# A change to a kernel

A Trainium2 kernel in raw Bass. Each change is traced through the code before it is run; then its result is given, and at the end why.

## The inputs

From the reference program:

~~~python
D_MODEL = 1024
BATCH = 1
SEQ = 512
DEPTH = 2
GRID_W = 64
CTX_LEN = 256
N_MIXERS = 2
RET_HEADS = 4
RET_QK_DIM = D_MODEL // RET_HEADS
RET_V_DIM = 2 * D_MODEL // RET_HEADS
RET_CHUNK = 128
ROPE_BASE = 10000.0
NA_HEADS = 16
NA_HEAD_DIM = D_MODEL // NA_HEADS
NA_MAX_KH = 8
NA_KW = 16
FFN_DIM = 2816
CONV_W = 3
NORM_EPS = 1e-6
kernel_name = "hybrid_retention_natten_convffn_dit"
_drawn_inputs = setup_inputs
def setup_inputs(seed: int = 0) -> dict:
    key = jax.random.key(seed)
    ks = jax.random.split(key, 24)
    f32 = jnp.float32
    n_ret = (DEPTH + 1) // 2
    n_na = DEPTH // 2
    kh = min(NA_MAX_KH, SEQ // GRID_W)
    nrm = lambda k, shape, fan_in: jax.random.normal(k, shape, f32) * fan_in ** -0.5
    hk = RET_HEADS * RET_QK_DIM
    hv = RET_HEADS * RET_V_DIM
    dlog0 = jnp.asarray(np.log(-np.log(1.0 - 2.0 ** (-5.0 - np.arange(RET_HEADS)))).astype(np.float32))
    return {
        "x": jax.random.normal(ks[0], (BATCH, SEQ, D_MODEL), f32),
        "c": jax.random.normal(ks[1], (BATCH, D_MODEL), f32),
        "ctx": jax.random.normal(ks[2], (BATCH, CTX_LEN, D_MODEL), f32),
        "c_ctx": jax.random.normal(ks[3], (D_MODEL,), f32),
        "ada_w": nrm(ks[4], (DEPTH, D_MODEL, 6 * D_MODEL), D_MODEL),
        "ada_b": 0.02 * jax.random.normal(ks[5], (DEPTH, 6 * D_MODEL), f32),
        "norm1_w": 1.0 + 0.02 * jax.random.normal(ks[6], (DEPTH, D_MODEL), f32),
        "norm2_w": 1.0 + 0.02 * jax.random.normal(ks[7], (DEPTH, D_MODEL), f32),
        "ret_w_in": nrm(ks[8], (n_ret, D_MODEL, 2 * hk + 2 * hv), D_MODEL),
        "ret_decay_fwd": dlog0[None] + 0.01 * jax.random.normal(ks[9], (n_ret, RET_HEADS), f32),
        "ret_decay_bwd": dlog0[None] + 0.01 * jax.random.normal(ks[10], (n_ret, RET_HEADS), f32),
        "ret_w_out": nrm(ks[11], (n_ret, hv, D_MODEL), hv),
        "na_w_qkv": nrm(ks[12], (n_na, D_MODEL, 3 * D_MODEL), D_MODEL),
        "na_rpb": 0.02 * jax.random.normal(ks[13], (n_na, NA_HEADS, 2 * kh - 1, 2 * NA_KW - 1), f32),
        "na_w_out": nrm(ks[14], (n_na, D_MODEL, D_MODEL), D_MODEL),
        "ffn_w_up": nrm(ks[15], (DEPTH, D_MODEL, 2 * FFN_DIM), D_MODEL),
        "ffn_conv_w": nrm(ks[16], (DEPTH, CONV_W, 2 * FFN_DIM), CONV_W),
        "ffn_conv_b": 0.02 * jax.random.normal(ks[17], (DEPTH, 2 * FFN_DIM), f32),
        "ffn_w_down": nrm(ks[18], (DEPTH, FFN_DIM, D_MODEL), FFN_DIM),
        "final_norm_w": 1.0 + 0.02 * jax.random.normal(ks[19], (D_MODEL,), f32),
    }
def setup_inputs(seed=0):
    import zlib
    import numpy as np
    out = dict(_drawn_inputs(seed))
    spreads = {}
    factors = {'norm1_w': 2.852,
     'norm2_w': 3.109,
     'na_rpb': 49.229,
     'ffn_conv_b': 3.662,
     'final_norm_w': 7.915}
    for name, (base, spread) in spreads.items():
        noise = np.random.default_rng([zlib.crc32(name.encode()), seed]).standard_normal(out[name].shape)
        drawn = base * np.exp(spread * noise) if base else spread * noise
        out[name] = __import__('jax').numpy.asarray(drawn.astype(out[name].dtype))
    for name, factor in factors.items():
        out[name] = (out[name] * factor).astype(out[name].dtype)
    return out
~~~

## The kernel

This version passes the check below. Parts that the changes do not touch are left out, as marked.

~~~python
from contextlib import ExitStack, contextmanager
import numpy as np
import concourse.bass as bass
from concourse import mybir
F32 = mybir.dt.float32
F32R = mybir.dt.float32r
ALU = mybir.AluOpType
ACT = mybir.ActivationFunctionType
P = 128
D = 1024
KC = D // P
LAT, CTX = 512, 256
TOK = LAT + CTX
ROWS, COLS = LAT // 64, 64
EPS = 1e-6
RH, RQK, RV = 4, 256, 512
VC = RV // P
TT = TOK // P
NH, ND, NKW = 16, 64, 16
NP = NH // 2
QB = 4
# ... lines 22 to 27 left out
PARTS = ((0, LAT, 0), (LAT, CTX, 1))
# ... lines 29 to 39 left out
    def up(self, k=1):
        self.n += k
        return self.now()
# ... lines 43 to 45 left out
def turns(eng, trips, steps):
    was = [(t, t.base, t.n) for t, _ in steps]
    with eng.Fori(0, trips) as i:
        for t, k in steps:
            t.base, t.n = eng.snap(i * k + t.now()), 0
        yield i
        left = [(j, t.n, k) for j, (t, k) in enumerate(steps) if t.n != k]
        assert not left, f"tallies (index, made, promised): {left}"
    for (t, base, n), (_, k) in zip(was, steps):
        t.base, t.n = base, n + trips * k
class AccLine:
    def __init__(self):
        self.full, self.taken, self.turn = Tally(), (Tally(), Tally()), 0
    def next(self, counted=True):
        i = self.turn
        self.turn = 1 - i
        full = self.full.up() if counted else None
        began = self.taken[i].began()
        before = self.taken[i].now()
        return i, full, (before if began else None), self.taken[i].up()
    def next_at(self, i):
        turn, self.turn = self.turn, i
        got = self.next()
        self.turn = turn
        return got
    def steps_at(self, tiles0, tiles1):
        return [(self.full, tiles0 + tiles1), (self.taken[0], tiles0), (self.taken[1], tiles1)]
    def steps(self, tiles, extra0=0):
        assert tiles % 2 == 0
        return [(self.full, tiles + extra0), (self.taken[0], tiles // 2 + extra0), (self.taken[1], tiles // 2)]
def backbone(nc, x_in, weights, ada_first, ada, cond_rows, small_in, bias_in, masks_in, park, out):
    ctx = ExitStack()
    with ctx:
        def sem(name):
            return ctx.enter_context(nc.semaphore(name))
        def sb(name, shape, dt=F32, stack=ctx):
            return stack.enter_context(nc.sbuf_tensor(name, shape, dt))
# ... lines 83 to 86 left out
        h_hi = sb("h_hi", [P, KC, TOK], F32R)
        h_lo = sb("h_lo", [P, KC, TOK], F32R)
# ... lines 89 to 92 left out
        mod = sb("mod", [P, 2, 48, 2])
# ... lines 94 to 97 left out
        ss = sb("ss", [P, TOK])
        S = [sb(f"scratch{i}", [P, 1024 if i == 3 else 896]) for i in range(4)]
# ... lines 100 to 133 left out
        with ExitStack() as stage:
# ... lines 135 to 137 left out
            nk_hi = sb("nk_hi", [P, 2, TOK], F32R, stage)
            nk_lo = sb("nk_lo", [P, 2, TOK], F32R, stage)
# ... lines 140 to 143 left out
            no_hi = sb("no_hi", [P, NP, LAT], F32R, stage)
            no_lo = sb("no_lo", [P, NP, LAT], F32R, stage)
            top = sb("top", [P, 2, 8], stack=stage)
        acc = [ctx.enter_context(nc.psum_tensor(f"acc{i}", [P, 2 * LAT], F32)) for i in range(2)]
        o_ps = ctx.enter_context(nc.psum_tensor("o_ps", [P, VC, LAT], F32))
        side = [o_ps[:, 2 * i:2 * i + 2, :].rearrange("p a t -> p (a t)") for i in range(2)]
        acc_full = sem("acc_full")
        acc_taken = [sem("acc_taken0"), sem("acc_taken1")]
        const_in, x_loaded, masks_loaded = sem("const_in"), sem("x_loaded"), sem("masks_loaded")
        raw_in = [sem("raw_in0"), sem("raw_in1")]
        hi_split, lo_split = sem("hi_split"), sem("lo_split")
        ada_start_in = [sem(f"ada_start_in{i}") for i in range(4)]
        rows_in, ada_in, ada_used, ada_started = sem("rows_in"), sem("ada_in"), sem("ada_used"), sem("ada_started")
        side_full, side_taken = sem("side_full"), [sem("side_taken0"), sem("side_taken1")]
        set_up = sem("set_up")
        cond_done = sem("cond_done")
        vec_step = sem("vec_step")
        sq_done, sq_added = sem("sq_done"), sem("sq_added")
        norm_t, h_hi_done, h_lo_done = sem("norm_t"), sem("h_hi_done"), sem("h_lo_done")
        dist_ready, decay_exp = sem("dist_ready"), sem("decay_exp")
        v_hi_done = sem("v_hi_done")
        rope_done, qk_hi_done = sem("rope_done"), sem("qk_hi_done")
        p_hi_done, p_lo_done, pv_done, o_taken = sem("p_hi_done"), sem("p_lo_done"), sem("pv_done"), sem("o_taken")
        gate_mul, gate_hi, gate_lo = sem("gate_mul"), sem("gate_hi"), sem("gate_lo")
        conv_done, silu_done, act_mul = sem("conv_done"), sem("silu_done"), sem("act_mul")
        act_hi_done, act_lo_done = sem("act_hi_done"), sem("act_lo_done")
        rel_in, bias_done, parked, x_back = sem("rel_in"), sem("bias_done"), sem("parked"), sem("x_back")
        n_hi_done = sem("n_hi_done")
        s_full, s_taken, max_done, exp_done = sem("s_full"), sem("s_taken"), sem("max_done"), sem("exp_done")
        prob_done, pt_hi_done = sem("prob_done"), sem("pt_hi_done")
        npv_done, no_taken = sem("npv_done"), sem("no_taken")
        q_full, q_taken = sem("q_full"), sem("q_taken")
        x_ready, x_out = sem("x_ready"), sem("x_out")
        SCORES = [(LAT + P * j, LAT, CTX, near, 384 - P * j, 4 + j) for j in range(2)]
        SCORES += [(P * j, 0, LAT, near, 384 - P * j, j) for j in range(4)]
        SCORES += [(LAT + P * j, 0, LAT, far, P - P * j, 4 + j) for j in range(2)]
        HEAD_CHUNKS = 12
        HEAD_TILES = 4 + 4 + 8 + 4
        HEAD_SIDE = 4
        block = ctx.enter_context(nc.Block())
        @block.sync
        def _(sp):
# ... lines 186 to 195 left out
            with sp.Fori(1, CHUNKS // 2) as i:
                for slot in range(2):
                    sp.wait_ge(lo_split, i * 2 + (slot - 1))
                    sp.dma_start(raw[slot][:, :], weights[bass.ds(i * 2 + slot, 1), :, :].rearrange("a p n -> p (a n)"))\
# ... lines 200 to 205 left out
        def _(pool):
# ... lines 207 to 210 left out
            with pool.Fori(1, 80) as i:
                pool.wait_ge(ada_used, i)
                pool.dma_start(ada_raw[:, :], ada[bass.ds(i, 1), :, :].rearrange("a p n -> p (a n)")).then_inc(ada_in, 16)
# ... lines 214 to 220 left out
            pool.dma_start(park, x[:, :, 0:LAT]).then_inc(parked, 16)
            rels, biases, taken = Tally(), Tally(), Tally()
            def load_rel(c, hh):
                pool.dma_start(rel[hh][:, :], bias_in[bass.ds(c * 2 + hh, 1), :, :].rearrange("a p n -> p (a n)"))\
                    .then_inc(rel_in, 16)
            def make_bias(hh):
                for m, (lo, n) in enumerate(((64, 192), (0, 256), (0, 192))):
                    nc.gpsimd.tensor_tensor(bias[hh][:, m, 0:n], rel[hh][:, lo:lo + n], masks[:, m, lo:lo + n], ALU.add)\
                        .then_inc(bias_done, 1)
# ... lines 230 to 233 left out
            pool.wait_ge(set_up, 2 + len(zeros))
            pool.wait_ge(rel_in, rels.up(32))
            make_bias(0)
            make_bias(1)
            with turns(pool, NP - 1, [(rels, 32), (biases, 6), (taken, 8)]) as c:
                pool.wait_ge(bias_done, biases.now())
                load_rel(c + 1, 0)
                load_rel(c + 1, 1)
                pool.wait_ge(rel_in, rels.up(32))
                for hh in range(2):
                    pool.wait_ge(s_taken, taken.up(4) + 1)
# ... lines 245 to 251 stand in the diff
            chunk = Tally()
            squares_added, h_split, p_split, o_left, gates_split, act_split = Tally(), Tally(), Tally(), Tally(), Tally(), Tally()
            slot, opened, value_tiles = [0], [None], {}
            def open_acc(counted=True):
                i, _, before, after = A.next(counted)
                if before is not None:
                    pe.wait_ge(acc_taken[i], before)
                opened[0] = (i, after)
                return acc[i]
            def open_side(got):
                i, _, before, after = got
                if before is not None:
                    pe.wait_ge(side_taken[i], before)
                return side[i]
            def next_chunk():
                pe.wait_ge(lo_split, chunk.up())
                i = slot[0]
                slot[0] = 1 - i
                return w_hi[i], w_lo[i]
            def product(tile, w, blocks, hi, lo, parts, ready=None):
                last = len(blocks) - 1
                for n, b in enumerate(blocks):
                    if ready is not None:
                        ready(n)
                    for m, (wt, mv) in enumerate(((w[0], hi), (w[0], lo), (w[1], hi))):
                        for c0, cn, _ in parts:
                            mm = nc.tensor.matmul(tile[:, c0:c0 + cn], wt[:, b * P:(b + 1) * P], mv[:, n, c0:c0 + cn],
                                                  start=(n == 0 and m == 0), stop=(n == last and m == 2))
                mm.then_inc(acc_full, 1)
            def project(hi, lo, parts, ready=None):
                w = next_chunk()
                product(open_acc(), w, range(KC), hi, lo, parts, ready)
# ... lines 284 to 296 left out
            def ones_tile(n, parts, on_side=False):
                pe.wait_ge(sq_added, squares_added.up(n))
# ... lines 299 to 301 left out
                mm.then_inc(side_full if on_side else acc_full, 1)
# ... lines 303 to 326 left out
            def turn_values(vc):
                i, after = value_tiles[vc]
                pe.wait_ge(acc_taken[i], after)
# ... lines 330 to 333 left out
            def scores(i):
# ... lines 335 to 340 left out
                mm.then_inc(acc_full, 1)
# ... lines 342 to 351 left out
            def head_attention():
                split_done = [A.taken[i].now() for i in range(2)]
                project(h_hi, h_lo, PARTS)
                for i in range(2):
                    pe.wait_ge(acc_taken[i], split_done[i])
# ... lines 357 to 374 left out
            def out_projection():
                pe.wait_ge(gate_lo, gates_split.up(VC))
                hi = vg_hi[:, :].rearrange("p (k t) -> p k t", k=VC)
                lo = vg_lo[:, :].rearrange("p (k t) -> p k t", k=VC)
# ... lines 379 to 401 left out
            def block_scores(i):
                hh, a = divmod(i, QB)
                pe.wait_ge(s_taken, s_left.now() + max(i, 1))
                tile = o_ps[:, 1 + i % 2, :]
                q = nq[:, hh, a * P:(a + 1) * P]
                w0, wn = WIN[a][0] * ROWS, WIN[a][1] * ROWS
                for c0, k0, n in ((0, w0, wn), (wn, LAT, CTX)):
                    for m, nk in enumerate((nk_hi, nk_lo)):
                        mm = nc.tensor.matmul(tile[:, c0:c0 + n], q, nk[:, hh, k0:k0 + n], start=(m == 0), stop=(m == 1))
                mm.then_inc(s_full, 1)
            def turn_probs(i):
                a = i % QB
                pe.wait_ge(prob_done, probs_ready.up())
                tile = open_at(0)
                for t in range(TILES[a][1] + 2):
                    mm = nc.tensor.transpose(tile[:, t * P:(t + 1) * P], prob[a][:, t * P:(t + 1) * P], ident)
                mm.then_inc(acc_full, 1)
            def pair_values(hh):
                pe.wait_ge(acc_taken[0], A.taken[0].now())
                if hh == 0:
                    pe.wait_ge(no_taken, pairs_done.now() + 1)
                for n, t in enumerate((4, 5, 0, 1, 2, 3)):
                    a0, a1 = (0, QB) if t >= 4 else (max(0, t - 1), min(QB, t + 2))
                    for m, (vt, pt) in enumerate(((nv_hi, pt_hi), (nv_hi, pt_lo), (nv_lo, pt_hi))):
                        mm = nc.tensor.matmul(o_ps[:, 0, a0 * P:a1 * P], vt[:, t, hh, :], pt[:, t, a0 * P:a1 * P],
                                              start=(hh == 0 and n == 0 and m == 0),
                                              stop=(hh == 1 and n == 5 and m == 2))
                mm.then_inc(npv_done, 1)
            LATENT = PARTS[:1]
            def open_at(i):
                _, _, before, after = A.next_at(i)
                pe.wait_ge(acc_taken[i], before)
# ... lines 434 to 444 stand in the diff
                if n1 == KC:
# ... lines 446 to 457 stand in the diff
                    mm = nc.tensor.transpose(tile[:, t * P:(t + 1) * P], S[2][:, t * P:(t + 1) * P], ident)
                mm.then_inc(acc_full, 1)
            def pair(following):
                pe.wait_ge(acc_taken[1], A.taken[1].now())
                pe.wait_ge(q_taken, q_left.now())
                block_scores(0)
                block_scores(1)
# ... lines 465 to 476 stand in the diff
                        if i < 2:
                            part(v, 4 + 2 * i, 6 + 2 * i)
# ... lines 479 to 499 stand in the diff
            head_attention()
            steps = [(chunk, 16), (squares_added, VC), (p_split, 8), (o_left, 2), (gates_split, VC)]
            with turns(pe, RH - 1, A.steps(HEAD_TILES + 8) + B.steps(HEAD_SIDE, 1) + steps):
                head_front(None, False)
                head_attention()
            out_projection()
            ones_tile(KC, PARTS)
            ffn(PARTS)
            ones_tile(KC, PARTS)
            ready = h_ready(h_split.now())
            part(values_or_keys(), 0, KC, ready)
            part(values_or_keys(), 0, KC)
            part(queries(), 0, KC)
            pe.wait_ge(set_up, 10)
            turn_pair_values()
            pair(True)
            steps = [(chunk, 6), (s_left, 16), (probs_ready, 16), (pairs_done, 2), (q_left, 2)]
            with turns(pe, (NP - 2) // 2, A.steps_at(18, 4) + steps):
                for _ in range(2):
# ... lines 519 to 526 stand in the diff
            ffn(LATENT)
            ones_tile(KC, LATENT)
        @block.scalar
        def _(act):
            A, B = AccLine(), AccLine()
            raws, slot = [Tally(), Tally()], [0]
            squares_added, normed, dists, ropes, p_split, value_steps, o_left = (Tally() for _ in range(7))
            gated_chunks, gates_split, convs, products, decays = Tally(), Tally(), Tally(), Tally(), Tally()
            def split():
                i = slot[0]
                slot[0] = 1 - i
                act.wait_ge(raw_in[i], raws[i].up(16))
                nc.scalar.activation(w_hi[i][:, :], raw[i][:, :], ACT.Copy).then_inc(hi_split, 1)
            def wait_full():
                i, full, _, after = A.next()
                act.wait_ge(acc_full, full)
                return i, acc[i]
            def wait_after():
                i, full, _, after = A.next()
                act.wait_ge(acc_full, full)
                return i, after
            def wait_side(got):
                i, full, _, _ = got
                act.wait_ge(side_full, full)
                return i, side[i]
            def squares(src, n, width):
                for k in range(n):
                    if k >= 2:
                        act.wait_ge(sq_added, squares_added.now() + k - 1)
                    nc.scalar.activation(S[k % 2][:, 0:width], src[:, k, 0:width], ACT.Square).then_inc(sq_done, 1)
                squares_added.up(n)
            def root(n, width, on_side=False):
                i, tile = wait_side(B.next_at(0)) if on_side else wait_full()
                nc.scalar.activation(ss[:, 0:width], tile[:, 0:width], ACT.Sqrt, bias=EPS, scale=1.0 / n)\
                  .then_inc((side_taken if on_side else acc_taken)[i], 1)
            def x_final():
                act.wait_ge(acc_taken[0], A.taken[0].now())
                act.wait_ge(acc_taken[1], A.taken[1].now())
            def final_square(i, after, m0, j, width):
                act.wait_ge(acc_taken[i], after)
                act.wait_ge(sq_added, squares_added.up() - 2)
                xm = x[:, bass.ds(m0 + j, 1), 0:width].rearrange("p a t -> p (a t)")
                nc.scalar.activation(S[j % 2][:, 0:width], xm, ACT.Square)\
                  .then_inc(sq_done, 1)
            def norm(layer, shift, parts, rooted=False):
# ... lines 572 to 574 left out
                for k in range(KC):
                    act.wait_ge(norm_t, normed.up())
                    for c0, cn, c in parts:
                        ins = nc.scalar.activation(h_hi[:, k, c0:c0 + cn], S[2 + k % 2][:, c0:c0 + cn], ACT.Identity,
                                                   bias=mod[:, layer, shift + k, c:c + 1])
                    ins.then_inc(h_hi_done, 1)
            def take_value(vc):
                i, tile = wait_full()
                nc.scalar.activation(vo[:, vc, :], tile[:, 0:TOK], ACT.Copy).then_inc(acc_taken[i], 1)
# ... lines 584 to 589 left out
            def key_hi(j):
                i, tile = wait_full()
                nc.scalar.activation(qk_hi[:, j, LAT:TOK], tile[:, LAT:TOK], ACT.Copy).then_inc(qk_hi_done, 1)
                split()
                act.wait_ge(rope_done, ropes.up())
                nc.scalar.activation(qk_hi[:, j, 0:LAT], S[2][:, 0:LAT], ACT.Copy).then_inc(qk_hi_done, 1)
# ... lines 596 to 623 left out
            def gate(g, i, tile):
                nc.scalar.activation(S[2 + g % 2][:, 0:TOK], tile[:, 0:TOK], ACT.Silu).then_inc(acc_taken[i], 1)
                split()
            def head_attention():
# ... lines 628 to 630 left out
                act.wait_ge(acc_taken[1 - i], queries_taken)
# ... lines 632 to 649 left out
                def gated_hi(g):
                    act.wait_ge(gate_mul, gated_chunks.up())
                    nc.scalar.activation(vg_hi[:, g * TOK:(g + 1) * TOK], vo[:, g, :], ACT.Copy).then_inc(gate_hi, 1)
# ... lines 653 to 661 left out
            def ffn(layer, parts, ends):
                width = parts[-1][0] + parts[-1][1]
                for n, size in enumerate(GROUPS):
                    with turns(act, size, A.steps(2) + [(raws[0], 16), (raws[1], 16), (convs, 2), (products, 1)]) as f:
                        nc.scalar.activation(nothing[:, :], silu_c[:, 0, 0:1], ACT.Silu)
                        for j in range(2):
# ... lines 668 to 671 left out
                            for c0, cn, c in parts:
                                ins = nc.scalar.activation(u[j][:, c0 + c + 1:c0 + c + 1 + cn], tile[:, c0:c0 + cn], ACT.Copy)
                            ins.then_inc(acc_taken[i], 1)
# ... lines 675 to 679 left out
                        nc.scalar.activation(act_hi[:, bass.ds(f, 1), 0:width].rearrange("p a t -> p (a t)"),
                                             S[3][:, 0:width], ACT.Copy).then_inc(act_hi_done, 1)
                    last = n == len(GROUPS) - 1
                    pairs = 3 if ends and last else 4
                    with turns(act, pairs, A.steps(2) + [(raws[0], 16), (raws[1], 16), (squares_added, 2 * last)]) as i:
                        for m in range(2):
                            t, after = wait_after()
# ... lines 687 to 689 left out
                    if pairs == 3:
                        for m in range(2):
                            t, after = wait_after()
# ... lines 693 to 708 left out
            steps = [(raws[0], 128), (raws[1], 128), (squares_added, VC), (dists, 1), (decays, 4), (ropes, 4), (p_split, 8)]
# ... lines 710 to 713 left out
            for c in range(OUT_SLOTS):
                for m in range(2):
                    t, after = wait_after()
                    if m:
                        split()
                    final_square(t, after, 2 * c, m, TOK)
            x_final()
            norm(0, 24, PARTS)
            ffn(0, PARTS, False)
            x_final()
            norm(1, 0, PARTS)
            maxima, values_done, q_tiles = Tally(), Tally(), Tally()
            def wait_at(i):
                _, full, _, after = A.next_at(i)
                act.wait_ge(acc_full, full)
                return i, acc[i]
            def exps(i):
                hh, a = divmod(i, QB)
                wn = WIN[a][1] * ROWS
                c0 = WIN[a][0] * ROWS - TILES[a][0] * P
# ... lines 734 to 739 left out
            def probs_hi(i):
                a = i % QB
                t, tile = wait_at(0)
                if i == 4:
                    act.wait_ge(npv_done, values_done.now() + 1)
                t0, tn = TILES[a]
                nc.scalar.activation(pt_hi[:, t0:t0 + tn, a * P:(a + 1) * P],
                                     tile[:, 0:tn * P].rearrange("p (t q) -> p t q", q=P), ACT.Copy)
                nc.scalar.activation(pt_hi[:, 4:6, a * P:(a + 1) * P],
                                     tile[:, tn * P:(tn + 2) * P].rearrange("p (t q) -> p t q", q=P), ACT.Copy)\
                  .then_inc(pt_hi_done, 1)
            def take_values():
# ... lines 752 to 764 stand in the diff
                    nc.scalar.activation(nq[0:ND, hh, :], o_ps[hh * ND:(hh + 1) * ND, 3, :], ACT.Copy, scale=ND ** -0.5)\
                      .then_inc(n_hi_done, 1)
                split()
            def take_turned_values():
                _, tile = wait_at(0)
                for hh in range(2):
                    own = slice(hh * ND, (hh + 1) * ND)
                    nc.scalar.activation(nv_hi[:, :, hh, own], tile[:, 0:TOK].rearrange("p (t v) -> p t v", v=P)[:, :, own],
                                         ACT.Copy).then_inc(n_hi_done, 1)
            def pair(c, following):
                exps(0)
                exps(1)
                for i in range(8):
                    probs_hi(i)
                    if i + 2 < 8:
# ... lines 780 to 787 stand in the diff
                nc.scalar.activation(no_hi[:, bass.ds(c, 1), :].rearrange("p a t -> p (a t)"), o_ps[:, 0, :], ACT.Copy)\
                  .then_inc(n_hi_done, 1)
# ... lines 790 to 796 stand in the diff
            act.wait_ge(parked, 16)
            pair(0, True)
            steps = [(raws[0], 48), (raws[1], 48), (maxima, 16), (values_done, 4), (q_tiles, 2)]
            with turns(act, (NP - 2) // 2, A.steps_at(18, 4) + steps) as i:
# ... lines 801 to 811 stand in the diff
            root(D, LAT)
        @block.vector
        def _(dve):
            A, B = AccLine(), AccLine()
            hi_splits, slot = Tally(), [0]
            h_split, ada_loads, own_steps, squares_made, h_hi_made, ada_made = (Tally() for _ in range(6))
            decays, v_hi_made, qk_hi_made, p_hi_made, gate_hi_made, act_hi_made = (Tally() for _ in range(6))
            silus, normed = Tally(), Tally()
            def step(ins):
                ins.then_inc(vec_step, 1)
                dve.wait_ge(vec_step, own_steps.up())
            def split():
                i = slot[0]
                slot[0] = 1 - i
                dve.wait_ge(hi_split, hi_splits.up())
                nc.vector.tensor_tensor(w_lo[i][:, :], raw[i][:, :], w_hi[i][:, :].bitcast(F32), ALU.subtract)\
                  .then_inc(lo_split, 1)
            def wait_full():
                i, full, _, after = A.next()
                dve.wait_ge(acc_full, full)
                return i, acc[i]
            def own_done():
                dve.wait_ge(acc_taken[0], A.taken[0].now())
                dve.wait_ge(acc_taken[1], A.taken[1].now())
            def add_squares(n, width):
                for k in range(n):
                    dve.wait_ge(sq_done, squares_made.up())
                    if k == 0:
                        ins = nc.vector.tensor_copy(ss[:, 0:width], S[0][:, 0:width])
                    else:
                        dve.wait_ge(sq_added, squares_made.now() - 1)
                        ins = nc.vector.tensor_tensor(ss[:, 0:width], ss[:, 0:width], S[k % 2][:, 0:width], ALU.add)
                    ins.then_inc(sq_added, 1)
            def add_square(j, width):
                dve.wait_ge(sq_done, squares_made.up())
                dve.wait_ge(sq_added, squares_made.now() - 1)
                nc.vector.tensor_tensor(ss[:, 0:width], ss[:, 0:width], S[j][:, 0:width], ALU.add).then_inc(sq_added, 1)
            def one_over(width, on_side=False):
                i, _, _, after = B.next_at(0) if on_side else A.next()
                dve.wait_ge((side_taken if on_side else acc_taken)[i], after)
                step(nc.vector.reciprocal(ss[:, 0:width], ss[:, 0:width]))
            def take_start():
                i, _, _, after = A.next(counted=False)
# ... lines 855 to 867 left out
                for at, made in products:
                    if at == 0:
                        dve.wait_ge(ada_started, 1)
                    ins = nc.vector.tensor_tensor(mod[:, 0, at:at + KC, :], made,
# ... lines 872 to 875 left out
                ins.then_inc(acc_taken[i], 1)
# ... lines 877 to 889 left out
            def norm(layer, which, shift, parts, by_column, inverted=False):
# ... lines 891 to 898 left out
                def scaled(k):
                    for c0, cn, c in parts:
# ... lines 901 to 904 left out
                        ins = nc.vector.scalar_tensor_tensor(o, a, norm_a[:, k, c:c + 1], b, ALU.mult, ALU.mult)
                    ins.then_inc(norm_t, 1)
                scaled(0)
                scaled(1)
                for k in range(KC):
                    dve.wait_ge(norm_t, normed.up())
                    dve.wait_ge(h_hi_done, h_hi_made.up())
                    for c0, cn, c in parts:
                        ins = nc.vector.scalar_tensor_tensor(h_lo[:, k, c0:c0 + cn], S[2 + k % 2][:, c0:c0 + cn],
                                                             mod[:, layer, shift + k, c:c + 1],
                                                             h_hi[:, k, c0:c0 + cn].bitcast(F32), ALU.add, ALU.subtract)
                    ins.then_inc(h_lo_done, 1)
# ... lines 917 to 1038 left out
            def ffn(layer, parts, with_ada, ends):
# ... lines 1040 to 1043 left out
                for n, size in enumerate(GROUPS):
# ... lines 1045 to 1048 left out
                    with turns(dve, size, A.steps(2) + steps) as f:
                        step(nc.vector.tensor_copy(taps[:, :], conv[:, layer, bass.ds(f + f0, 1), :].rearrange("p a c -> p (a c)")))
                        for j in range(2):
                            i, _, _, after = A.next()
# ... lines 1053 to 1059 left out
                            nc.vector.scalar_tensor_tensor(S[j][:, 0:width], u[j][:, 2:2 + width], tap(2), S[j][:, 0:width],
                                                           ALU.mult, ALU.add).then_inc(conv_done, 1)
# ... lines 1062 to 1065 left out
                        for c0, cn, c in parts:
                            ins = nc.vector.tensor_tensor(S[3][:, c0:c0 + cn], S[2][:, c0 + c:c0 + c + cn],
                                                          S[1][:, c0 + c:c0 + c + cn], ALU.mult)
                        ins.then_inc(act_mul, 1)
                        dve.wait_ge(act_hi_done, act_hi_made.up())
                        w = parts[-1][0] + parts[-1][1]
                        hi, lo = (z[:, bass.ds(f, 1), 0:w].rearrange("p a t -> p (a t)") for z in (act_hi, act_lo))
                        nc.vector.tensor_tensor(lo, S[3][:, 0:w], hi.bitcast(F32), ALU.subtract).then_inc(act_lo_done, 1)
# ... lines 1074 to 1083 left out
                    steps = [(hi_splits, 2), (ada_loads, 16 * loads), (ada_made, loads), (squares_made, 2 * last)]
# ... lines 1085 to 1102 left out
            def pads():
                for j in range(2):
                    for c in (0, LAT + 1, TOK + 2):
                        ins = nc.vector.memset(u[j][:, c:c + 1], 0.0)
                ins.then_inc(conv_done, 1)
# ... lines 1108 to 1122 left out
            steps = [(ada_loads, 128), (hi_splits, 16), (own_steps, 19), (squares_made, VC), (ada_made, 8), (decays, 4)]
# ... lines 1124 to 1129 left out
            norm(0, 2, 24, PARTS, False)
            ffn(0, PARTS, True, False)
            norm(1, 1, 0, PARTS, True)
            n_hi_made, score_tiles, exps_made, pt_hi_made, biases_made, q_tiles = (Tally() for _ in range(6))
            def wait_at(i):
                _, full, _, _ = A.next_at(i)
                dve.wait_ge(acc_full, full)
                return i, acc[i]
            def maximum(i):
                hh, a = divmod(i, QB)
                n = WIN[a][1] * ROWS + CTX
                dve.wait_ge(s_full, score_tiles.up())
                nc.vector.memset(top[:, i % 2, 5:6], 0.0)
                nc.vector.tensor_tensor_reduce(S[i % 2][:, 0:n], o_ps[:, 1 + i % 2, 0:n], bias[hh][:, MASKS[a], 0:n], 1.0, -3e38,
                                               ALU.add, ALU.max, top[:, i % 2, 0:1]).then_inc(s_taken, 1)
                dve.wait_ge(s_taken, score_tiles.now() + 1)
                nc.vector.tensor_scalar(top[:, i % 2, 1:2], top[:, i % 2, 0:1], -1.0, None, ALU.mult).then_inc(max_done, 1)
            def scale_probs(i):
                dve.wait_ge(exp_done, exps_made.up())
                step(nc.vector.tensor_tensor(top[:, i % 2, 4:5], top[:, i % 2, 2:3], top[:, i % 2, 3:4], ALU.add))
                step(nc.vector.reciprocal(top[:, i % 2, 4:5], top[:, i % 2, 4:5]))
                nc.vector.tensor_scalar(prob[i % QB][:, :], prob[i % QB][:, :], top[:, i % 2, 4:5], None, ALU.mult)\
                  .then_inc(prob_done, 1)
            def probs_lo(i):
                a = i % QB
                t, tile = wait_at(0)
                dve.wait_ge(pt_hi_done, pt_hi_made.up())
                t0, normed = TILES[a]
                for z0, zn, c0 in ((t0, normed, 0), (4, 2, normed * P)):
                    hi, lo = (z[:, z0:z0 + zn, a * P:(a + 1) * P] for z in (pt_hi, pt_lo))
# ... lines 1160 to 1174 stand in the diff
                    dve.wait_ge(n_hi_done, n_hi_made.up())
                    ins = nc.vector.scalar_tensor_tensor(nq[ND:P, hh, :], o_ps[hh * ND:(hh + 1) * ND, 3, :], ND ** -0.5,
                                                         nq[0:ND, hh, :].bitcast(F32), ALU.mult, ALU.subtract)
                ins.then_inc(q_taken, 1)
                split()
            def take_turned_values():
                t, tile = wait_at(0)
                dve.wait_ge(n_hi_done, n_hi_made.up(2))
                for hh in range(2):
                    own = slice(hh * ND, (hh + 1) * ND)
                    ins = nc.vector.tensor_tensor(nv_lo[:, :, hh, own], tile[:, 0:TOK].rearrange("p (t v) -> p t v", v=P)[:, :, own],
                                                  nv_hi[:, :, hh, own].bitcast(F32), ALU.subtract)
                ins.then_inc(acc_taken[t], 1)
            def pair(c, following):
                dve.wait_ge(bias_done, biases_made.up(6))
                maximum(0)
                maximum(1)
                scale_probs(0)
                for i in range(8):
                    if i + 2 < 8:
                        maximum(i + 2)
                    if i + 1 < 8:
                        scale_probs(i + 1)
                    probs_lo(i)
                    if following:
                        if i == 1:
# ... lines 1201 to 1210 stand in the diff
                hi, lo = (z[:, bass.ds(c, 1), :].rearrange("p a t -> p (a t)") for z in (no_hi, no_lo))
                nc.vector.tensor_tensor(lo, o_ps[:, 0, :], hi.bitcast(F32), ALU.subtract).then_inc(no_taken, 1)
                if following:
                    take_turned_values()
            nc.vector.memset(top[:, 0, 5:6], 0.0).then_inc(s_taken, 1)
# ... lines 1216 to 1223 stand in the diff
            pair(0, True)
            steps = [(hi_splits, 6), (own_steps, 32), (n_hi_made, 18), (score_tiles, 16), (exps_made, 16)]
            steps += [(pt_hi_made, 16), (biases_made, 12), (q_tiles, 2)]
            with turns(dve, (NP - 2) // 2, A.steps_at(18, 4) + steps) as i:
# ... lines 1228 to 1243 stand in the diff
            norm(1, 3, 24, PARTS[:1], False)
            ffn(1, PARTS[:1], False, True)
            own_done()
            one_over(LAT)
            for k in range(KC):
                step(nc.vector.tensor_tensor(x[:, k, 0:LAT], x[:, k, 0:LAT], ss[:, 0:LAT], ALU.mult))
                nc.vector.tensor_scalar(x[:, k, 0:LAT], x[:, k, 0:LAT], norm_w[:, 4, k:k + 1], None, ALU.mult)\
                  .then_inc(x_ready, 1)
def tiled(w):
    *lead, k, m = w.shape
    n = len(lead)
# ... lines 1255 to 1332 left out
def kernel(**inputs):
# ... lines 1334 to 1346 left out
    parts = {
# ... lines 1348 to 1360 left out
    park = nc.dram_tensor("park_dram", (P, KC, LAT), F32, kind="Internal").ap()
# ... lines 1362 to 1366 left out
~~~

## The check

Each version is built for the chip and then run in the instruction-level simulator with its race detector on. The run must end, and the outputs must be finite and agree with the reference within bounds. A version can fail by a data race, a semaphore race, a deadlock, NaN or inf, wrong values, a read of memory that it has not written, or a refusal by the build. The simulator fills memory that was never written with NaN and refuses most reads of bytes that still belong to an earlier tile. The race detector takes semaphore waits and drains, with what follows from them, as order. Queue order serves between TensorE's matmuls and transposes, except in the row-tile case below; on another engine it does not order a compute instruction's write after an earlier compute instruction's read, whatever the distance. It also counts as data races, when nothing orders them, two engines on one PSUM bank and 32-partition quadrant, reads included; two matmuls from different row tiles of one tiling mode into one bank and quadrant; and two Pool instructions in which different Q7 cores both read or both write the same 16 partitions, the cores being counted from each operand's start partition. A wait on an engine's compute instruction covers its earlier compute instructions. Most reads of SBUF or PSUM bytes last written under another tensor's name are refused, padding included.

## Change 1, to the kernel above

~~~diff
--- before.py
+++ after.py
@@ -245,7 +245,8 @@
                     make_bias(hh)
             pool.wait_ge(npv_done, 2 * NP)
             pool.wait_ge(parked, 16)
-            pool.dma_start(x[:, :, 0:LAT], park).then_inc(x_back, 16)
+            for k in range(0, KC, 2):
+                pool.dma_start(x[:, k:k + 2, 0:LAT], park[:, k:k + 2, :]).then_inc(x_back, 16)
         @block.tensor
         def _(pe):
             A, B = AccLine(), AccLine()
@@ -434,11 +435,11 @@
                 opened[0] = (i, after)
                 return acc[i]
             def part(job, n0, n1, ready=None):
-                tile, w, parts, done = job
+                tile, w, parts, done, hi, lo = job
                 for n in range(n0, n1):
                     if ready is not None:
                         ready(n)
-                    for m, (wt, mv) in enumerate(((w[0], h_hi), (w[0], h_lo), (w[1], h_hi))):
+                    for m, (wt, mv) in enumerate(((w[0], hi), (w[0], lo), (w[1], hi))):
                         for c0, cn, _ in parts:
                             mm = nc.tensor.matmul(tile[:, c0:c0 + cn], wt[:, n * P:(n + 1) * P], mv[:, n, c0:c0 + cn],
                                                   start=(n == 0 and m == 0), stop=(n == KC - 1 and m == 2))
@@ -446,12 +447,18 @@
                     mm.then_inc(done, 1)
             def values_or_keys():
                 w = next_chunk()
-                return open_at(1), w, PARTS, acc_full
+                return open_at(1), w, PARTS, acc_full, h_hi, h_lo
             def queries():
                 if q_left.began():
                     pe.wait_ge(q_taken, q_left.now())
                 q_left.up()
-                return o_ps[:, 3, :], next_chunk(), LATENT, q_full
+                return o_ps[:, 3, :], next_chunk(), LATENT, q_full, h_hi, h_lo
+            def outputs(m):
+                w = next_chunk()
+                _, _, before, _ = A.next_at(1)
+                if m == 0:
+                    pe.wait_ge(acc_taken[1], before)
+                return acc[1][:, m * LAT:(m + 1) * LAT], w, LATENT, acc_full, no_hi, no_lo
             def turn_pair_values():
                 tile = open_at(0)
                 for t in range(TT):
@@ -465,12 +472,13 @@
                 if following:
                     v = values_or_keys()
                     part(v, 0, 4)
+                else:
+                    y0 = outputs(0)
+                    part(y0, 0, 4)
                 for i in range(8):
                     if i + 2 < 8:
                         block_scores(i + 2)
                     if i == 4:
-                        if following:
-                            part(k, 3, 5)
                         pair_values(0)
                     turn_probs(i)
                     if following:
@@ -479,21 +487,34 @@
                         elif i == 2:
                             k = values_or_keys()
                             part(k, 0, 2)
-                        elif i == 3:
-                            part(k, 2, 3)
-                        elif i == 5:
-                            part(k, 5, 6)
+                        elif i < 6:
+                            part(k, 2 * (i - 2), 2 * (i - 1))
                         elif i == 6:
-                            part(k, 6, 8)
                             q = queries()
-                            part(q, 0, 4)
-                        elif i == 7:
-                            part(q, 4, 8)
+                            part(q, 0, 3)
+                        else:
+                            part(q, 3, 8)
+                    else:
+                        if i == 0:
+                            part(y0, 4, 6)
+                        elif i == 1:
+                            pe.wait_ge(no_taken, NP)
+                            part(y0, 6, 7)
+                            y1 = outputs(1)
+                            part(y1, 0, 1)
+                        elif i < 4:
+                            part(y1, 2 * i - 3, 2 * i - 1)
+                        elif i < 6:
+                            part(y1, i + 1, i + 2)
                 pair_values(1)
                 s_left.up(8)
                 pairs_done.up()
                 if following:
                     turn_pair_values()
+                else:
+                    pe.wait_ge(no_taken, NP + 1)
+                    part(y0, 7, 8)
+                    part(y1, 7, 8)
             pe.wait_ge(cond_done, 1)
             start_ada()
             head_front(0, True)
@@ -519,8 +540,7 @@
                     pair(True)
             pair(False)
             h_split.up(KC)
-            pe.wait_ge(no_taken, NP + 1)
-            with turns(pe, 4, A.steps(2) + [(chunk, 2)]):
+            with turns(pe, 3, A.steps(2) + [(chunk, 2)]):
                 for _ in range(2):
                     project(no_hi, no_lo, LATENT)
             ones_tile(KC, LATENT)
@@ -752,13 +772,14 @@
                 _, tile = wait_at(1)
                 nc.scalar.activation(S[2][:, 0:TOK], tile[:, 0:TOK], ACT.Copy).then_inc(acc_taken[1], 1)
                 split()
-            def take_keys():
-                _, tile = wait_at(1)
-                for hh in range(2):
-                    for half in range(2):
-                        nc.scalar.activation(nk_hi[half * ND:(half + 1) * ND, hh, :], tile[hh * ND:(hh + 1) * ND, 0:TOK],
-                                             ACT.Copy).then_inc(n_hi_done, 1)
-                split()
+            def take_keys(hh, full):
+                if hh == 0:
+                    act.wait_ge(acc_full, full)
+                for half in range(2):
+                    nc.scalar.activation(nk_hi[half * ND:(half + 1) * ND, hh, :], acc[1][hh * ND:(hh + 1) * ND, 0:TOK],
+                                         ACT.Copy).then_inc(n_hi_done, 1)
+                if hh == 1:
+                    split()
             def take_queries():
                 act.wait_ge(q_full, q_tiles.up())
                 for hh in range(2):
@@ -780,8 +801,10 @@
                         exps(i + 2)
                     if following and i == 1:
                         take_values()
-                    if following and i == 6:
-                        take_keys()
+                    if following and i == 5:
+                        _, keys_full, _, _ = A.next_at(1)
+                    if following and i >= 6:
+                        take_keys(i - 6, keys_full)
                 if following:
                     take_queries()
                 act.wait_ge(npv_done, values_done.up(2))
@@ -790,7 +813,9 @@
                 if following:
                     take_turned_values()
             take_values()
-            take_keys()
+            _, keys_full, _, _ = A.next_at(1)
+            take_keys(0, keys_full)
+            take_keys(1, keys_full)
             take_queries()
             act.wait_ge(set_up, 10)
             take_turned_values()
@@ -801,11 +826,16 @@
                 for j in range(2):
                     pair(2 * i + (1 + j), True)
             pair(NP - 1, False)
-            with turns(act, 4, A.steps(2) + [(raws[0], 16), (raws[1], 16), (squares_added, 2)]) as i:
+            for m in range(2):
+                _, full, _, after = A.next_at(1)
+                act.wait_ge(acc_full, full)
+                split()
+                final_square(1, after, 0, m, LAT)
+            with turns(act, 3, A.steps(2) + [(raws[0], 16), (raws[1], 16), (squares_added, 2)]) as i:
                 for m in range(2):
                     t, after = wait_after()
                     split()
-                    final_square(t, after, 2 * i, m, LAT)
+                    final_square(t, after, 2 * i + 2, m, LAT)
             x_final()
             norm(1, 24, PARTS[:1])
             ffn(1, PARTS[:1], True)
@@ -1160,15 +1190,17 @@
                     ins = nc.vector.tensor_tensor(lo, tile[:, c0:c0 + zn * P].rearrange("p (t q) -> p t q", q=P),
                                                   hi.bitcast(F32), ALU.subtract)
                 ins.then_inc(acc_taken[t], 1)
-            def take_keys():
-                t, tile = wait_at(1)
-                for hh in range(2):
-                    dve.wait_ge(n_hi_done, n_hi_made.up(2))
-                    for half in range(2):
-                        own = slice(half * ND, (half + 1) * ND)
-                        ins = nc.vector.tensor_tensor(nk_lo[own, hh, :], tile[hh * ND:(hh + 1) * ND, 0:TOK],
-                                                      nk_hi[own, hh, :].bitcast(F32), ALU.subtract)
-                ins.then_inc(acc_taken[t], 1)
+            def take_keys(hh, full):
+                if hh == 0:
+                    dve.wait_ge(acc_full, full)
+                dve.wait_ge(n_hi_done, n_hi_made.up(2))
+                for half in range(2):
+                    own = slice(half * ND, (half + 1) * ND)
+                    ins = nc.vector.tensor_tensor(nk_lo[own, hh, :], acc[1][hh * ND:(hh + 1) * ND, 0:TOK],
+                                                  nk_hi[own, hh, :].bitcast(F32), ALU.subtract)
+                if hh == 1:
+                    ins.then_inc(acc_taken[1], 1)
+                    split()
             def take_queries():
                 dve.wait_ge(q_full, q_tiles.up())
                 for hh in range(2):
@@ -1201,10 +1233,10 @@
                             A.next_at(1)
                         if i == 2:
                             split()
-                        if i == 6:
-                            take_keys()
-                        if i == 7:
-                            split()
+                        if i == 5:
+                            _, keys_full, _, _ = A.next_at(1)
+                        if i >= 6:
+                            take_keys(i - 6, keys_full)
                 if following:
                     take_queries()
                 dve.wait_ge(n_hi_done, n_hi_made.up(1))
@@ -1216,8 +1248,9 @@
             nc.vector.memset(top[:, 1, 5:6], 0.0).then_inc(no_taken, 1)
             wait_at(1)
             split()
-            take_keys()
-            split()
+            _, keys_full, _, _ = A.next_at(1)
+            take_keys(0, keys_full)
+            take_keys(1, keys_full)
             take_queries()
             dve.wait_ge(set_up, 10)
             take_turned_values()
@@ -1228,16 +1261,24 @@
                 for j in range(2):
                     pair(2 * i + (1 + j), True)
             pair(NP - 1, False)
+            step(nc.vector.memset(ss[:, :], 0.0))
+            def add_output(i, j, tile):
+                ins_x = x[:, bass.ds(2 * i + j, 1), 0:LAT].rearrange("p a (r c) -> p c (a r)", c=COLS)
+                return nc.vector.scalar_tensor_tensor(
+                    ins_x, tile.rearrange("p (c r) -> p c r", r=ROWS),
+                    mod[:, 1, bass.ds(2 * i + (16 + j), 1), 0:1].rearrange("p a c -> p (a c)"), ins_x, ALU.mult, ALU.add)
             dve.wait_ge(x_back, 16)
-            step(nc.vector.memset(ss[:, :], 0.0))
-            with turns(dve, 4, A.steps(2) + [(hi_splits, 2), (squares_made, 2)]) as i:
+            for m in range(2):
+                _, full, _, _ = A.next_at(1)
+                dve.wait_ge(acc_full, full)
+                add_output(0, m, acc[1][:, m * LAT:(m + 1) * LAT]).then_inc(acc_taken[1], 1)
+                split()
+                add_square(m, LAT)
+            dve.wait_ge(x_back, 64)
+            with turns(dve, 3, A.steps(2) + [(hi_splits, 2), (squares_made, 2)]) as i:
                 for m in range(2):
                     t, tile = wait_full()
-                    xv = x[:, bass.ds(2 * i + m, 1), 0:LAT].rearrange("p a (r c) -> p c (a r)", c=COLS)
-                    nc.vector.scalar_tensor_tensor(
-                        xv, tile[:, 0:LAT].rearrange("p (c r) -> p c r", r=ROWS),
-                        mod[:, 1, bass.ds(2 * i + (16 + m), 1), 0:1].rearrange("p a c -> p (a c)"), xv,
-                        ALU.mult, ALU.add).then_inc(acc_taken[t], 1)
+                    add_output(i + 1, m, tile[:, 0:LAT]).then_inc(acc_taken[t], 1)
                     split()
                     add_square(m, LAT)
             pads()
~~~

### Trace

1. The hunks in order.
 - Pool: one DMA of `park` into `x[:, :, 0:LAT]` becomes four, each over two `k` rows, each adding 16 to `x_back`.
 - PE: `part` takes its moving operands from the job, and a new `outputs(m)` targets half `m` of `acc[1]`.
 - PE `pair`: key steps are respaced, and in the last pair `y0` and `y1` are accumulated from `no_hi`/`no_lo`, with waits on `no_taken`. The later loop drops from four trips to three.
 - ACT: `take_keys` is split in two by `hh`, and the first two output tiles are squared outside the loop.
 - DVE: the same key split. The `ss` memset moves before the `x_back` wait. The first two outputs are added after `x_back` reaches 16, the rest after 64.

2. Do the respaced key blocks still cover 0 to 8? At i=2, `part(k, 0, 2)`. For i=3, 4, 5, `part(k, 2 * (i - 2), 2 * (i - 1))` gives 2..4, 4..6, 6..8. Queries get 0..3 at i=6 and 3..8 at i=7. Every `n` is made once and each `stop` falls at n=7.

3. Does `keys_full` name the right increment? PE order is `turn_probs(5)`, the end of the keys, `turn_probs(6)`. ACT and DVE both call `A.next_at(1)` at i=5 after the tile 0 call for 5 and before the one for 6. The numbers agree. The set-up call takes the number directly, as `wait_at(1)` did.

4. Can ACT overwrite `nk_hi` while scores still read it? `block_scores(7)` is issued at i=5, before the last key matmul. That matmul's `acc_full` increment covers earlier PE instructions. Both ACT and DVE wait on `keys_full` at `hh == 0`, so the scores are finished.

5. Do ACT and DVE meet on one bank and quadrant of `acc[1]`? ACT with hh=0 reads partitions 0..63, and DVE waits `n_hi_made.up(2)` before reading them. ACT with hh=1 then reads 64..127, in other quadrants, and DVE waits two more. ACT increments `n_hi_done` four times and DVE consumes two plus two. `acc_taken[1]` rises once, after DVE's last read. No collision there. The key `split` on each engine comes after the keys were full, so the weight slot is free.

6. The last pair, number 7: are its `no_hi` rows written before they are read? `no_taken` starts with one increment from the memset and gains one per pair. In pair 6, `pair_values(0)` waits for 7, which covers rows 0 to 5. `part(y0, 0, 4)` and `part(y0, 4, 6)` use only those rows. At i=1 the wait for NP=8 covers row 6, before `part(y0, 6, 7)`. Row 7 is read after `pe.wait_ge(no_taken, NP + 1)`, that is 9. DVE raises `no_taken` only after waiting for ACT's high half, so both halves are covered.

7. The `y1` blocks: 0..1 at i=1, 1..3 at i=2, 3..5 at i=3, 5..6 at i=4, 6..7 at i=5, then 7..8. All eight are made. `y0` has 0..4, 4..6, 6..7, 7..8. Could the two open groups clear each other's written bits? `acc[1]` is `2 * LAT` = 1024 fp32, 4096 bytes, two banks. `y0` takes columns 0..511 and `y1` 512..1023. The Trainium skill's page "PSUM — Partial Sum Buffer" limits a start flag's clearing to the 2 KiB bank it writes, so each group keeps its bits. The probability transposes go to `acc[0]`.

8. Are the counts of the output tiles consistent? `outputs` calls `A.next_at(1)` twice on PE. ACT and DVE do the same after their eight tile 0 calls. The two `acc_full` increments come from the final `part(y0, 7, 8)` and `part(y1, 7, 8)`, after all transposes. DVE raises `acc_taken[1]` twice, and the next use of `acc[1]` waits for both. `next_at` restores the turn, so the alternating loop starts as before. Chunks are 2 + 3*2 = 8, the former total.

9. Are the weights for `y0` and `y1` ready, and kept? ACT and DVE split two chunks ahead. Pair 6 makes three splits for three chunks, so both slots are ready at its end. The next split into the slot of `y0` follows the wait for `y0` full, and likewise for `y1`. No cycle of waits appears here.

10. Is the moved `ss` memset safe? DVE has by then finished `pair(NP - 1, False)`, where its wait on `n_hi_done` follows ACT's wait on `npv_done`. PE's probability work is therefore done, even if the omitted lines place a view there. `step` waits for the memset before the adds.

11. The restore of `x`. Pool issues, without a wait between them, DMAs for rows 0..1, 2..3, 4..5 and 6..7, all on `x_back`. DVE executes `dve.wait_ge(x_back, 16)` and then `add_output(0, 0, ...)`, which reads and writes row 0, and then row 1. The question is whether 16 means that the first DMA landed.

12. The totals run from 0 to 64. The value 16 can be a sum of increments from any of the four DMAs. The Trainium skill's page "DMA: Bandwidth & Descriptors" says that up to 16 SDMA engines finish independently, each posting +1, and that two DMAs in flight on one semaphore can pass a threshold before the earlier one has landed. For example, twelve increments from the first DMA and four from the second meet 16 while a share of rows 0..1 is outstanding. Sharing one queue does not make 16 name the first DMA: the same page says that the same engine or queue does not order two DMAs.

13. Does another line order the first DMA before the wait? Pool's earlier `npv_done` and `parked` waits are before all four issues. The `acc_full` wait on DVE concerns PE only. ACT does not wait on `x_back`. Nothing separates the four increments, so the wait stays ambiguous. The final wait for 64 equals the whole total and is sound, but it comes after both adds into rows 0 and 1.

14. Weighing: the key split, the two-bank accumulation, the tallies and the `no_taken` thresholds all close. The fault is the wait at 16 on a semaphore with four unordered DMAs in flight. It is present on every schedule, since it depends on no timing. Its consequence, DVE touching rows 0..1 against the first DMA's writes, is a data race behind it. The direct form is a wait that different increments can meet, so the forecast is a semaphore race, with a data race report as the alternative.

Verdict before the run: it fails with a semaphore race (chance of passing: 4 in 100).

### Result

The version failed with a semaphore race.

~~~text
SemaphoreRace: DVE (I-8826) waits for semaphore $149 x_back >= 16, which can be met by Pool (I-194) (incremented it to 16) and also by Pool (I-197) (incremented it to 64): on hardware the wait may pass after either.
~~~

## Trying a fix

Steps 11 to 14 found this fault: DVE (I-8826) waits `x_back >= 16`, which Pool (I-194) or Pool (I-197), the first and last restore DMAs, can meet. The repair gives rows 0..1 their own semaphore, leaving all four DMAs in flight.

~~~diff
--- before.py
+++ after.py
@@ -169,4 +169,5 @@
         act_hi_done, act_lo_done = sem("act_hi_done"), sem("act_lo_done")
         rel_in, bias_done, parked, x_back = sem("rel_in"), sem("bias_done"), sem("parked"), sem("x_back")
+        x_rest = sem("x_rest")
         n_hi_done = sem("n_hi_done")
         s_full, s_taken, max_done, exp_done = sem("s_full"), sem("s_taken"), sem("max_done"), sem("exp_done")
@@ -247,5 +248,5 @@
             pool.wait_ge(parked, 16)
             for k in range(0, KC, 2):
-                pool.dma_start(x[:, k:k + 2, 0:LAT], park[:, k:k + 2, :]).then_inc(x_back, 16)
+                pool.dma_start(x[:, k:k + 2, 0:LAT], park[:, k:k + 2, :]).then_inc(x_back if k == 0 else x_rest, 16)
         @block.tensor
         def _(pe):
@@ -1275,5 +1276,5 @@
                 split()
                 add_square(m, LAT)
-            dve.wait_ge(x_back, 64)
+            dve.wait_ge(x_rest, 48)
             with turns(dve, 3, A.steps(2) + [(hi_splits, 2), (squares_made, 2)]) as i:
                 for m in range(2):
~~~

`x_back` now receives only the first DMA's 16, so its wait covers rows 0..1. `x_rest` receives three times 16, and the wait for 48 needs every one of them before rows 2..7 are touched. The added risks are one more semaphore and a fault elsewhere in the respaced pair that the first message hid. The key split, tallies and output groups close when recounted, so a pass is likely. Chance of passing: 88 in 100.

The patched version passed the check.

The run confirms that the patched version passes the simulator's check; it was not run on a chip. The patch cures the fault: 16 is the whole count of `x_back` and 48 the whole count of `x_rest`. It gives up no overlap, since four DMAs stay in flight and rows 0 and 1 can still be used before the rest have landed. Its price is one more semaphore.

## Why change 1 failed

A threshold below the total of several DMAs in flight does not name a DMA: as the Trainium skill's page "DMA: Bandwidth & Descriptors" has it, their engines finish independently and fill one count together. Before the change a single DMA raised `x_back`, so 16 was its whole count. By that page a chip can be harmed: 16 may be reached while part of rows 0 and 1 is still to land, so an add may read stale input or be overwritten by the late write. That outcome was not run.

The trace in hindsight. The forecast of a semaphore race was right. Steps 11 to 13 decided it, and they hold. Recounted: `no_taken` 7 covers rows 0 to 5, 8 covers row 6 and 9 covers row 7; the chunks make 2 + 3*2 = 8.
Step 10 rests partly on omitted lines for what `ss` may share. The patched version keeps the key split, the `outputs` tiles and the early `ss` memset, so under the simulator these raise no fault; the chip is not settled by that.

To carry over. When one DMA is cut into several on the same semaphore, check each wait below the full total: with the pieces issued together, a partial count does not say which piece has landed.
